# A change to a kernel

A Trainium2 kernel in raw Bass. Each change is traced through the code before it is run; then its result is given, and at the end why.

## The inputs

From the reference program:

~~~python
D_MODEL = 1024
BATCH = 1
SEQ = 4096
DEPTH = 1
DEC_BATCH = 8
DEC_SEQ = 16
PAST_LEN = 1024
CHUNK = 64
SSD_WIDTH = D_MODEL // 2
SSD_HEAD_DIM = 64
SSD_HEADS = SSD_WIDTH // SSD_HEAD_DIM
SSD_GROUPS = 2
SSD_HEADS_PER_GROUP = SSD_HEADS // SSD_GROUPS
SSD_STATE = 128
CONV_WIDTH = 4
CONV_DIM = SSD_WIDTH + 2 * SSD_GROUPS * SSD_STATE
GMLP_WIDTH = D_MODEL - SSD_WIDTH
GMLP_GROUPS = 8
GMLP_GROUP_DIM = GMLP_WIDTH // GMLP_GROUPS
GMLP_CHUNK = 128
IN_PROJ = SSD_WIDTH + CONV_DIM + SSD_HEADS + 2 * GMLP_WIDTH
N_EXPERT_GROUPS = 4
EXPERTS_PER_GROUP = 8
N_EXPERTS = N_EXPERT_GROUPS * EXPERTS_PER_GROUP
TOP_K_IN_GROUP = 2
D_EXPERT = 256
MOE_BLOCK = 128
EPS = 1e-6
kernel_name = "hybrid_ssd_gmlp_hmoe_stream_step"
~~~

The reference program's inputs, by name, type and shape:

~~~text
x_prompt: float32 [1, 4096, 1024]
x_sample: float32 [8, 16, 1024]
cache_conv: float32 [1, 8, 3, 1024]
state_ssm: float32 [1, 8, 8, 64, 128]
norm1_g: float32 [1, 1024]
w_in: float32 [1, 1024, 2568]
conv_w: float32 [1, 4, 1024]
conv_b: float32 [1, 1024]
dt_bias: float32 [1, 8]
a_log: float32 [1, 8]
d_skip: float32 [1, 8]
ssm_norm_g: float32 [1, 512]
ln_v_g: float32 [1, 512]
ln_v_b: float32 [1, 512]
w_spatial: float32 [1, 8, 128, 128]
b_spatial: float32 [1, 8, 128]
w_out: float32 [1, 1024, 1024]
norm2_g: float32 [1, 1024]
w_router_group: float32 [1, 1024, 4]
b_router_group: float32 [1, 4]
w_router_expert: float32 [1, 1024, 32]
b_router_expert: float32 [1, 32]
w_gate: float32 [1, 32, 1024, 256]
w_up: float32 [1, 32, 1024, 256]
w_down: float32 [1, 32, 256, 1024]
final_norm_g: float32 [1024]
~~~

## The kernel

This version passes the check below. Parts that the changes do not touch are left out, as marked.

~~~python
from contextlib import ExitStack
import concourse.bass as bass
from concourse import mybir
F32 = mybir.dt.float32
I32 = mybir.dt.int32
U32 = mybir.dt.uint32
ALU = mybir.AluOpType
ACT = mybir.ActivationFunctionType
AX = mybir.AxisListType
P = 128
D = 1024
KD = D // P
SEQ = 4096
NP = SEQ // P
NT = NP + 1
T = NT * P
SB, SL = 8, 16
# ... lines 18 to 25 left out
NG, EG = 4, 8
NE = NG * EG
DE = 256
NR = NG + NE
# ... lines 30 to 35 left out
NBLK = 2 * T // P + NE
EPS = 1e-6
ARTANH = (2.000000007681758, 0.6666632164140268, 0.40024595229739224, 0.27965157758356346, 0.28157778304302755)
BIG = 1e30
class Steps:
    def __init__(self, eng, sem, fence=lambda n, k: None):
        self.eng, self.sem, self.base, self.n, self.fence = eng, sem, 0, 0, fence
    def inc(self, ins):
        self.n += 1
        ins.then_inc(self.sem, 1)
    def wait(self):
        self.eng.wait_ge(self.sem, self.base + self.n)
        self.fence(self.base, 0)
    def link(self, ins):
        self.inc(ins)
        self.wait()
    def loop_begin(self, per_turn):
        self.before, self.per_turn = self.base + self.n, per_turn
    def loop_at(self, turn):
        self.base, self.n = turn * self.per_turn + self.before, 0
    def loop_end(self, turns):
        assert self.n == self.per_turn, (self.n, self.per_turn)
        self.base, self.n = self.before + turns * self.per_turn, 0
def after(eng, sem, n):
    if isinstance(n, int) and n <= 0:
        return
    eng.wait_ge(sem, n)
DVE_TURN, POOL_TURN = 102, 32
def build(nc, x_prompt, x_sample, cache_conv, state_ssm, norm1_g, w_in, conv_w, conv_b, dt_bias, a_log,
# ... lines 65 to 68 left out
    with ctx:
        def sb(name, shape, dt=F32):
            return ctx.enter_context(nc.sbuf_tensor(name, shape, dt))
        def ps(name, shape):
            return ctx.enter_context(nc.psum_tensor(name, shape, F32))
        def sem(name):
            return ctx.enter_context(nc.semaphore(name))
        x2_d = nc.dram_tensor("x2_rows", [T, D], F32).ap()
        h2_d = nc.dram_tensor("h2_rows", [T, D], F32).ap()
        ys_d = nc.dram_tensor("expert_rows", [NBLK * P, D], F32).ap()
        slot_d = nc.dram_tensor("slot_tokens", [NE * T, 1], I32).ap()
        ARENA = KD * INP
        arena = sb("arena", [P, ARENA])
        w_in_sb = arena[:, :].rearrange("p (k n) -> p k n", k=KD)
        w_out_sb = sb("w_out_sb", [P, KD, D])
        ident = sb("ident", [P, P])
# ... lines 85 to 88 left out
        ones = sb("ones", [P, P])
        row_s = sb("row_s", [P, SB])
        iota_g = sb("iota_g", [P, NG])
        iota_e = sb("iota_e", [P, NE])
        neg_half = sb("neg_half", [P, 2])
# ... lines 94 to 99 left out
        aneg_b = sb("aneg_b", [P, H])
        rb_b = sb("rb_b", [P, NR])
# ... lines 102 to 108 stand in the diff
        hT = [sb(f"hT{u}", [P, KD, P]) for u in range(2)]
        xbc = sb("xbc", [P, CD])
# ... lines 111 to 123 left out
        tmp = sb("tmp", [P, W])
        ycat = sb("ycat", [P, D])
# ... lines 126 to 132 stand in the diff
        e_in = sb("e_in", [P, 3 * H])
        e_out = sb("e_out", [P, 3 * H])
        bn6 = sb("bn6", [P, 6])
        mv = sb("mv", [P, 2])
        sq = sb("sq", [P, 4])
        rs = sb("rs", [P, 8])
        lgs = sb("lgs", [P, NR])
        rt = sb("rt", [P, 16])
        gex = sb("gex", [P, NG + 1])
        gexo = sb("gexo", [P, NG + 1])
        eqt = sb("eqt", [P, NE])
        em = sb("em", [P, NE])
        oh = sb("oh", [P, 3, NE])
        rk = sb("rk", [P, NE])
        carry = sb("carry", [P, NE])
# ... lines 148 to 159 stand in the diff
        SS = ps("SS", [P, 2, 512])
        YB = ps("YB", [P, 512])
        MB = ps("MB", [P, 512])
        dt_p, acs_p, tot_p = MB[:, 0:H], MB[:, H:2 * H], MB[:, 2 * H:3 * H]
# ... lines 164 to 170 stand in the diff
            dt_done dt_read lg_read cb_read rank_read dtneg_ready dtexp_ready dtrec_ready dt_ready trid_ready acs_done bcast_done
# ... lines 172 to 183 stand in the diff
        win_loaded = [sem(f"win_loaded{k}") for k in range(2)]
        const_loaded, ws_loaded, wout_loaded = sem("const_loaded"), sem("ws_loaded"), sem("wout_loaded")
        slots_zeroed, scattered = sem("slots_zeroed"), sem("scattered")
# ... lines 187 to 200 stand in the diff
        x2_tiles = x2_d.rearrange("(t p) d -> t p d", p=P)
        h2_tiles = h2_d.rearrange("(t p) d -> t p d", p=P)
        ys_tiles = ys_d.rearrange("(t p) d -> t p d", p=P)
        def at_tile(tiles, t):
            if isinstance(t, int):
                return tiles[t, :, :]
            return tiles[bass.ds(t, 1), :, :].rearrange("a p d -> (a p) d")
# ... lines 208 to 211 left out
        used = [0]
        def take(n):
            used[0] += n
            assert used[0] <= ARENA, used[0]
            return arena[:, used[0] - n:used[0]]
# ... lines 217 to 223 left out
        xT_s = take(CB * SB * (SL + CW - 1)).rearrange("p (b q l) -> p b q l", b=CB, q=SB)
        cache_sb = take(CD)
        adt_e = take(W)
        st_dec = take(4 * SB)
# ... lines 228 to 244 stand in the diff
            return ap.rearrange("p a b -> p (a b)")
        class Turn:
# ... lines 247 to 253 left out
        def over_tiles(eng, turn, steps=None, per_turn=0):
            turn(Turn(0, 0))
            turn(Turn(0, 1))
            last = NP // 2 - 2
# ... lines 258 to 268 left out
        def transpose8(pe, src, waits, done):
# ... lines 270 to 277 left out
        def project(pe, u, out, col, n, done, waits):
# ... lines 279 to 283 left out
        def pe_turn(pe, tn):
# ... lines 285 to 291 left out
            before = (lambda b: [("xT_out", 3 + b)]) if tn.first else \
# ... lines 293 to 443 left out
            nc.tensor.transpose(MB[:, 0:NROW], rows[0:NROW, :], ident[0:NROW, 0:NROW]).then_inc(s["cols_full"], 1)
# ... lines 445 to 591 left out
        V = nc.vector
# ... lines 593 to 596 left out
        def dve_turn(dve, st, tn):
# ... lines 598 to 610 left out
            for w in range(CW - 1, -1, -1):
                for c in range(CB):
                    if tn.sample:
                        src, dst = xT_s[:, c, :, w:w + SL], xc[:, c, :].rearrange("p (q l) -> p q l", q=SB)
                    else:
                        src, dst = xT[:, c, w:w + P], xc[:, c, :]
                    if w == CW - 1:
                        ins = V.tensor_scalar(dst, src, tap[:, w, c:c + 1], cols[:, R_CBIAS + c:R_CBIAS + c + 1], ALU.mult, ALU.add)
                    else:
                        ins = V.scalar_tensor_tensor(out=dst, in0=src, scalar=tap[:, w, c:c + 1], in1=dst, op0=ALU.mult, op1=ALU.add)
# ... lines 621 to 640 left out
            for g in range(G):
                ins = V.tensor_tensor(dec[:, half(g), :], dec[:, half(g), :],
# ... lines 643 to 687 left out
                V.tensor_tensor(x_res[u][:, c], x_res[u][:, c], PB[b][:, :], ALU.add).then_inc(s["x2_half"], 1)
# ... lines 689 to 750 left out
            V.tensor_tensor(carry[:, :], carry[:, :], cnt_p, ALU.add).then_inc(s["rank_read"], 1)
# ... lines 752 to 768 left out
        def dve_sample_masks(dve, st):
# ... lines 770 to 775 left out
            for g in range(G):
                ins = V.tensor_tensor(bmask[:, g, :, :],
# ... lines 778 to 789 left out
                V.tensor_tensor(o, o, SS[:, 1, :].rearrange("p (q n) -> p q n", q=4), ALU.add).then_inc(s["smp_new"], 1)
# ... lines 791 to 800 left out
            V.tensor_copy(cols[:, :], MB[:, 0:NROW]).then_inc(s["cols_out"], 1)
# ... lines 802 to 819 left out
        def fence(n, k):
            if not isinstance(n, int):
                nc.gpsimd.tensor_tensor(spare[:, k:k + 1], neg_half[:, 0:1], neg_half[:, 0:1], ALU.mult)
# ... lines 823 to 825 left out
        def pool_turn(pool, st, tn):
# ... lines 827 to 839 left out
            root(pool, st, rs[:, 2:4], sq[:, 2:4], 1.0 / 256, 2).then_inc(s["yr_ready"], 1)
# ... lines 841 to 845 left out
            if isinstance(i, int) and i == NP - 1:
                pool.wait_ge(s["dt_done"], NT)
                nc.gpsimd.memset(ws_nat[:, :, :], 0.0).then_inc(s["smp_zero"], 1)
            pool.wait_ge(s["x2sq_ready"], i + 1)
            fence(i, 1)
            root(pool, st, rs[:, 1:2], sq[:, 1:2], 1.0 / D, 1).then_inc(s["x2r_ready"], 1)
        def pool_v(pool, st, t):
            pool.wait_ge(s["bn_ready"], t + 1)
            fence(t, 1)
            root(pool, st, rs[:, 4:5], mv[:, 1:2], 1.0, 1).then_inc(s["vr_ready"], 1)
# ... lines 856 to 875 left out
        def pool_scatter(pool, i):
# ... lines 877 to 880 left out
            for k in range(2):
                nc.gpsimd.indirect_dma_start(out=slot_d[:, :], out_offset=bass.IndirectOffsetOnAxis(ap=slots[:, k:k + 1], axis=0),
                                             in_=slots[:, 2:3], in_offset=None).then_inc(scattered, 16)
        def pool_phase1(pool):
            g = nc.gpsimd
            st = Steps(pool, pool_step, fence)
# ... lines 887 to 893 stand in the diff
            st.link(g.memset(slot_zero[:], 0))
            select(ident[:], ident[:], ALU.not_equal, 1.0, 0, [[-1, P]], 1)
            select(tri[:], ones[:], ALU.is_ge, 0.0, 0, [[1, P]], -1)
            select(stri[:], ones[:], ALU.is_gt, 0.0, 0, [[1, P]], -1)
# ... lines 898 to 900 left out
            select(q_of, ones[:].rearrange("p (q l) -> p q l", q=SB), ALU.is_ge, 0.0, 0, [[-SL, SB], [0, SL]], 1)
            select(q_of, q_of, ALU.is_ge, 0.0, SL - 1, [[SL, SB], [0, SL]], -1)
# ... lines 903 to 913 stand in the diff
                if t == 1:
                    pool.wait_ge(s["x_scaled"], 1)
                root(pool, st, rs[:, 0:1], sq[:, 0:1], 1.0 / D, 1).then_inc(s["xr_ready"], 1)
# ... lines 917 to 920 left out
        def sp_turn(sp, tn):
            i, j, u = tn.i, tn.j, tn.u
            v = 1 - u
            if tn.next3:
                sp.wait_ge(s["xT_full"], 2 * (i + 2))
                sp.dma_start(x_in[v][:, :], input_tile(i + 3)).then_inc(x_loaded[v], 16)
            if tn.prev:
                sp.wait_ge(s["h2_ready"], i)
                sp.dma_start(at_tile(x2_tiles, i - 1), x_res[v][:, :]).then_inc(x2_stored, 16)
                sp.dma_start(at_tile(h2_tiles, i - 1), h2[:, :]).then_inc(h2_stored, 16)
# ... lines 931 to 936 stand in the diff
                sp.wait_ge(s["dt_done"], NT)
                sp.dma_start(cache_sb[0:SB * (CW - 1), :], cache_conv.rearrange("a q l c -> (a q l) c")).then_inc(smp_cache_loaded, 16)
# ... lines 939 to 943 left out
            if tn.sample:
                sp.wait_ge(s["xbc1_out"], NT)
                for k in range(CW - 1):
                    sp.dma_start(conv_sample[0, :, k, :], xbc[SL - CW + 1 + k::SL, :]).then_inc(convs_stored, 16)
                sp.wait_ge(s["v_ready"], NT)
                sp.dma_start(gmlp_v_sample.rearrange("a q l c -> (a q l) c"), gv[:, :]).then_inc(vs_stored, 16)
            if tn.end:
                sp.wait_ge(s["smp_new"], 8)
                sp.dma_start(ssm_sample.rearrange("a q (b h) d n -> (h d) (a q) b n", b=4), st_old).then_inc(ssm_stored, 16)
                sp.wait_ge(s["stateT_out"], 1)
                sp.dma_start(ssm_prompt.rearrange("a q (b h) d n -> (h d) (a q b) n", b=4),
                             tmp[:, :].rearrange("p (b n) -> p b n", b=4)).then_inc(ssm_stored, 16)
        def sp_phase1(sp):
            for u in range(2):
                sp.dma_start(x_in[u][:, :], input_tile(u)).then_inc(x_loaded[u], 16)
            def row(dst, src):
                sp.dma_start(dst, src).then_inc(const_loaded, 16)
                count[0] += 1
            count = [0]
# ... lines 963 to 983 left out
            sp.dma_start(x_res[0][:, :], input_tile(0)).then_inc(res_loaded[0], 16)
            sp.dma_start(w_out_sb[:, :, :], w_out[0, :, :].rearrange("(k p) n -> p k n", p=P)).then_inc(wout_loaded, 16)
            sp.wait_ge(s["xT_full"], 2)
            sp.dma_start(x_in[0][:, :], input_tile(2)).then_inc(x_loaded[0], 16)
            sp.wait_ge(s["consts"], 1)
            for k in range(8):
                sp.dma_start(slot_d.rearrange("(c p n) a -> c p (n a)", c=8, p=P)[k, :, :], slot_zero[:, :]).then_inc(slots_zeroed, 16)
            over_tiles(sp, lambda tn: sp_turn(sp, tn))
        TAB_OFF, TAB_SLOT, TAB_WAIT = 0, 1, 2
# ... lines 993 to 1035 stand in the diff
            pk = flat(pickk[:, :, :])
            st.link(V.tensor_copy(pickk[:, :, :], picks[:, :, 0:2]))
            st.link(V.tensor_tensor(pos_t, over_t(iota_e[:, :]), pk.rearrange("p (t a) -> p t a", a=1).broadcast_to(shape2), ALU.is_equal))
# ... lines 1039 to 1042 left out
        def sp_phase2(sp):
            def load(e, slot):
                w = SLOT[slot]
                gup = w[:, 0:KD * 2 * DE].rearrange("p (k n) -> p k n", k=KD)
                dn = w[:, KD * 2 * DE:].rearrange("p (k n) -> p k n", k=2)
                def of(x):
                    return x[0, e, :, :] if isinstance(e, int) else x[0, bass.ds(e, 1), :, :].rearrange("a k n -> (a k) n")
# ... lines 1050 to 1101 stand in the diff
            after(pe, s["hb_ready"], b - 1)
            for k in range(KD):
# ... lines 1104 to 1273 stand in the diff
            pe_phase1(pe)
            pe_phase2(pe)
# ... lines 1276 to 1294 stand in the diff
            sp_phase2(sp)
            sp_phase3(sp)
# ... lines 1297 to 1312 left out
    for i, shape in enumerate(_OUTS):
# ... lines 1314 to 1317 left out
~~~

## The check

Each version is built for the chip and then run in the instruction-level simulator with its race detector on. The run must end, and the outputs must be finite and agree with the reference within bounds. A version can fail by a data race, a semaphore race, a deadlock, NaN or inf, wrong values, a read of memory that it has not written, or a refusal by the build. The simulator fills memory that was never written with NaN and refuses most reads of bytes that still belong to an earlier tile. The race detector takes semaphore waits and drains, with what follows from them, as order. Queue order serves between TensorE's matmuls and transposes, except in the row-tile case below; on another engine it does not order a compute instruction's write after an earlier compute instruction's read, whatever the distance. It also counts as data races, when nothing orders them, two engines on one PSUM bank and 32-partition quadrant, reads included; two matmuls from different row tiles of one tiling mode into one bank and quadrant; and two Pool instructions in which different Q7 cores both read or both write the same 16 partitions, the cores being counted from each operand's start partition. A wait on an engine's compute instruction covers its earlier compute instructions. Most reads of SBUF or PSUM bytes last written under another tensor's name are refused, padding included.

## Change 1, to the kernel above

~~~diff
--- before.py
+++ after.py
@@ -102,7 +102,6 @@
         wr_sb = sb("wr_sb", [P, KD, NR])
         wsT = sb("wsT", [P, H, P])
         slot_zero = sb("slot_zero", [P, NE * T // P // 8], I32)
-        iota_b = sb("iota_b", [P, NBLK])
         cols = sb("cols", [P, NROW])
         x_in = [sb(f"x_in{u}", [P, D]) for u in range(2)]
         x_res = [sb(f"x_res{u}", [P, D]) for u in range(2)]
@@ -126,7 +125,8 @@
         tT = sb("tT", [P, KD, P])
         h2 = sb("h2", [P, D])
         rows = h2[0:NROW, 0:P]
-        iota_i = ycat[:, 0:NR + 1 + NBLK].bitcast(I32)
+        iota_i = ycat[:, 0:NR + 1].bitcast(I32)
+        slots32 = ycat[:, 0:NE].bitcast(I32)
         dt_t = sb("dt_t", [P, H])
         adt = sb("adt", [P, H])
         dtw = sb("dtw", [P, 8, H])
@@ -148,12 +148,13 @@
         slots = sb("slots", [P, 3], I32)
         spare = sb("spare", [P, 4])
         picks = sb("picks", [P, NT, 6])
-        pend_i = sb("pend_i", [P, NE], I32)
-        tab = sb("tab", [P, 3, NBLK], I32)
+        pend_i = sb("pend_i", [P, P], I32)
+        tab = sb("tab", [P, 4, P], I32)
+        misc = sb("misc", [P, 1], I32)
+        tcol = sb("tcol", [P, 5])
+        tok0 = sb("tok0", [P, 1])
         rowpos = sb("rowpos", [P, NT, 2], I32)
         idx = [sb(f"idx{u}", [P, 1], I32) for u in range(2)]
-        fidx = [sb(f"fidx{u}", [P, 2], I32) for u in range(2)]
-        wts = sb("wts", [P, 2])
         hb2 = [gv[:, 0:DE], gv[:, DE:2 * DE]]
         PB = [ps(f"PB{u}", [P, 512]) for u in range(2)]
         TB = [ps(f"TB{u}", [P, 4, P]) for u in range(2)]
@@ -164,7 +165,7 @@
         cb_p = MB[:, 32:32 + G * P]
         lg_p, rk_p, cnt_p = MB[:, 288:288 + NR], MB[:, 324:324 + NE], MB[:, 356:356 + NE]
         sd_p = MB[:, 400:400 + 4 * SB]
-        names = """started consts w_scaled eout_a cols_full cols_out ws_full ws_out states_zero
+        names = """consts w_scaled eout_a cols_full cols_out ws_full ws_out
             xsq_ready xr_ready x_scaled xT_full xT_out
             proj0 proj1 proj_gv proj_gu proj_z xbc0_out xbc1_out gv_out gu_out z_out
             xbcT_full xbcT_out halo_saved conv_done zs_ready xc_ready cb_done xb_full xb_out
@@ -172,12 +173,12 @@
             ein_ready eout_ready seg_done decay_ready dec_ready xw_ready
             mixed_done bn_ready vr_ready v_ready ycat_hi
             ydiag_done yoff_done states_done state_ready gated_ready ysq_ready yr_ready ycat_ready
-            ycT_full ycT_out out0 out1 x2_half x2_ready x2sq_ready x2r_ready h2_ready
+            ycT_full ycT_out out0 out1 x2_half x2sq_ready x2r_ready h2_ready
             h2T_full h2T_out logits_done gexin_ready gexout_ready pick_ready rank_done slots_ready
             smp_zero smp_cache_T smp_cache_out smp_ws_T smp_ws_out smp_st_T smp_st_out smp_masks smp_dec_full
             smp_dec_out smp_new stateT_full stateT_out
-            fenced tables gx_T gx_out0 gx_out1 gu_full silu_out hb_ready hbT_full hbT_out dn_full dn_out0 dn_out1
-            idx_free fin_idx fin_sq fin_r fin_out""".split()
+            tab_cols tab_rows tab_half fenced tables gx_T gx_out0 gx_out1 gu_full silu_out hb_ready hbT_full hbT_out dn_full dn_out0 dn_out1
+            fin_add fin_idx fin_sq fin_r fin_out""".split()
         s = {n: sem(n) for n in names}
         x_loaded = [sem(f"x_loaded{u}") for u in range(2)]
         res_loaded = [sem(f"res_loaded{u}") for u in range(2)]
@@ -187,14 +188,14 @@
         x2_stored, h2_stored = sem("x2_stored"), sem("h2_stored")
         convp_stored, convs_stored, vs_stored, ssm_stored = (sem(n) for n in ("convp_stored", "convs_stored", "vs_stored", "ssm_stored"))
         smp_cache_loaded, smp_st_loaded, smp_ws_loaded = sem("smp_cache_loaded"), sem("smp_st_loaded"), sem("smp_ws_loaded")
-        w_loaded = sem("w_loaded")
+        w_loaded, ys_filled = sem("w_loaded"), sem("ys_filled")
         idx_loaded = [sem(f"idx_loaded{u}") for u in range(2)]
         gathered = [sem(f"gathered{u}") for u in range(2)]
         ys_stored = [sem(f"ys_stored{u}") for u in range(2)]
-        fx_loaded = [sem(f"fx_loaded{u}") for u in range(2)]
-        fy_gathered = [sem(f"fy_gathered{u}") for u in range(2)]
+        fx_loaded = [sem(f"fx_loaded{r}") for r in range(4)]
+        fy_gathered = [sem(f"fy_gathered{r}") for r in range(4)]
         fy_stored = [sem(f"fy_stored{u}") for u in range(2)]
-        gf_loaded, fin_w, fin_one, fin_add, pool_fin = (sem(n) for n in ("gf_loaded", "fin_w", "fin_one", "fin_add", "pool_fin"))
+        gf_loaded, fin_w, fin_one, pool_fin = (sem(n) for n in ("gf_loaded", "fin_w", "fin_one", "pool_fin"))
         dve_step, pool_step = sem("dve_step"), sem("pool_step")
         x_tiles = x_prompt.rearrange("a (t p) d -> (a t) p d", p=P)
         y_tiles = y_prompt.rearrange("a (t p) d -> (a t) p d", p=P)
@@ -228,17 +229,17 @@
         used[0] = 0
         WSLOT = KD * 2 * DE + 2 * D
         SLOT = [take(WSLOT) for _ in range(2)]
-        cmp_t = take(NBLK * NE).rearrange("p (b e) -> p b e", e=NE)
-        tab_i = take(2 * NE).bitcast(I32)
-        tab_f = take(2 * NBLK).rearrange("p (a b) -> p a b", a=2)
-        tab_b = take(NBLK).bitcast(I32)
         pickk = take(2 * NT).rearrange("p (t a) -> p t a", a=2)
         pos_t = take(2 * NT * NE).rearrange("p (t e) -> p t e", e=NE)
         used[0] = 0
-        y_row = [[take(D) for _ in range(2)] for _ in range(2)]
+        FB = 4
+        y_row = [[take(D) for _ in range(2)] for _ in range(FB)]
+        x_row = [take(D) for _ in range(FB)]
         fin_o = [take(D) for _ in range(2)]
         gf_b = take(D)
         fin_s = take(D)
+        fidx = [take(2).bitcast(I32) for _ in range(FB)]
+        wts = [take(2) for _ in range(FB)]
         def half(b):
             return slice(4 * b, 4 * b + 4)
         def flat(ap):
@@ -887,7 +888,7 @@
             def select(out, in_, op, fill, base, pattern, mult):
                 st.link(g.affine_select(out=out, in_=in_, compare_op=op, fill=fill, base=base, pattern=pattern,
                                         channel_multiplier=mult))
-            g.memset(neg_half[:], -0.5).then_inc(s["started"], 1)
+            st.inc(g.memset(neg_half[:], -0.5))
             st.inc(g.memset(ident[:], 0.0))
             st.inc(g.memset(ones[:], 1.0))
             st.inc(g.memset(row_s[:], 1.0))
@@ -903,11 +904,10 @@
             st.link(g.tensor_tensor(tri_s[:], tri[:], blk_s[:], ALU.mult))
             st.inc(g.iota(iota_i[:, 0:NG], pattern=[[1, NG]], base=-NG, channel_multiplier=0))
             st.inc(g.iota(iota_i[:, NG:NR], pattern=[[1, NE]], base=-NE, channel_multiplier=0))
-            st.inc(g.iota(iota_i[:, NR:NR + 1], pattern=[[1, 1]], base=0, channel_multiplier=1))
-            st.link(g.iota(iota_i[:, NR + 1:], pattern=[[1, NBLK]], base=0, channel_multiplier=0))
+            st.link(g.iota(iota_i[:, NR:NR + 1], pattern=[[1, 1]], base=0, channel_multiplier=1))
             st.inc(g.tensor_copy(iota_g[:], iota_i[:, 0:NG]))
             st.inc(g.tensor_copy(iota_e[:], iota_i[:, NG:NR]))
-            st.inc(g.tensor_copy(iota_b[:], iota_i[:, NR + 1:]))
+            st.inc(g.tensor_copy(tok0[:], iota_i[:, NR:NR + 1]))
             g.tensor_copy(tok_id[:], iota_i[:, NR:NR + 1]).then_inc(s["consts"], 1)
             for t in range(2):
                 pool.wait_ge(s["xsq_ready"], t + 1)
@@ -931,6 +931,8 @@
             if tn.next:
                 after(sp, x2_stored, 16 * i)
                 sp.dma_start(x_res[v][:, :], input_tile(i + 1)).then_inc(res_loaded[v], 16)
+            if tn.next:
+                sp.dma_start(at_tile(ys_tiles, 2 * T // P + i), at_tile(x_tiles, i)).then_inc(ys_filled, 16)
             if isinstance(i, int) and i == NP - 1:
                 sp.wait_ge(s["xbc1_out"], NP)
                 sp.dma_start(conv_prompt[0, 0, :, :], xbc[P - CW + 1:, :]).then_inc(convp_stored, 16)
@@ -993,43 +995,69 @@
         hTb = xdt[:, 0:2 * P].rearrange("p (k t) -> p k t", k=2)
         silu_g = [ycat[:, 0:DE], ycat[:, DE:2 * DE]]
         YBv = YB[:, 0:2 * P].rearrange("p (k t) -> p k t", k=2)
-        def over_blocks(eng, turn):
-            turn(0, 0, False)
-            turn(0, 1, False)
-            last = NBLK // 2 - 1
-            with eng.Fori(1, last) as j:
-                turn(j, 0, False)
-                turn(j, 1, False)
-            turn(last, 0, False)
-            turn(last, 1, True)
+        SURE = 2 * T // P // 2
+        def entry(eng, row, at, low, high):
+            return eng.value_load(tab[0:1, row, bass.ds(at, 1)], min_val=low, max_val=high)
+        def pairs_used(eng):
+            return eng.value_load(misc[0:1, 0:1], min_val=SURE, max_val=NBLK // 2)
+        def over_pairs(eng, pair):
+            used = pairs_used(eng)
+            pair(0)
+            with eng.Fori(1, SURE) as j:
+                pair(j)
+            with eng.Fori(SURE, NBLK // 2) as j:
+                with eng.If(j < used):
+                    pair(j)
+            return used
         def dve_tables(dve, st):
-            cnt, nb, pend, pstart = eqt[:, :], em[:, :], oh[:, 0, :], oh[:, 1, :]
-            st.link(V.tensor_scalar(tab_i[:, 0:NE], carry[:, :], float(P - 1), None, ALU.add))
-            st.link(V.tensor_scalar(tab_i[:, NE:2 * NE], tab_i[:, 0:NE], 7, None, ALU.logical_shift_right))
-            st.link(V.tensor_copy(nb, tab_i[:, NE:2 * NE]))
+            nb, some, pend, pstart, nth = (eqt[:, :], em[:, :], oh[:, 0, :], oh[:, 1, :], oh[:, 2, :])
+            ni = slots32[:, 0:NE]
+            col = [rt[:, c:c + 1] for c in range(12)]
+            block, ebase, kth, start, place, last = col[0:6]
+            st.link(V.tensor_scalar(ni, carry[:, :], float(P - 1), None, ALU.add))
+            st.link(V.tensor_scalar(ni, ni, 7, None, ALU.logical_shift_right))
+            st.link(V.tensor_copy(nb, ni))
+            st.inc(V.tensor_scalar(some, nb, 1.0, None, ALU.min))
             st.link(V.tensor_tensor_scan(out=pend, data0=ones[:, 0:NE], data1=nb, initial=0.0, op0=ALU.mult, op1=ALU.add))
+            st.link(V.memset(some[:, 0:1], 1.0))
             st.inc(V.tensor_tensor(pstart, pend, nb, ALU.subtract))
-            st.link(V.tensor_scalar(pend_i[:, :], pend, 1.0, None, ALU.add))
-            shape = [P, NBLK, NE]
-            def over_b(x):
-                return x.rearrange("p (a e) -> p a e", a=1).broadcast_to(shape)
-            def over_e(x):
-                return x.rearrange("p (b a) -> p b a", a=1).broadcast_to(shape)
-            st.link(V.tensor_tensor(cmp_t, over_b(pend), over_e(iota_b[:, :]), ALU.is_le))
-            st.link(V.tensor_reduce(tab_f[:, 0, :], cmp_t, AX.X, ALU.add))
-            st.link(V.tensor_scalar(tab_f[:, 0, :], tab_f[:, 0, :], float(NE - 1), float(-NE), ALU.min, ALU.add))
-            st.link(V.tensor_tensor(cmp_t, over_b(iota_e[:, :]), over_e(tab_f[:, 0, :]), ALU.is_equal))
-            st.link(V.tensor_tensor(cmp_t, cmp_t, over_b(pstart), ALU.mult))
-            st.link(V.tensor_reduce(tab_f[:, 1, :], cmp_t, AX.X, ALU.add))
-            st.link(V.tensor_tensor(tab_f[:, 1, :], iota_b[:, :], tab_f[:, 1, :], ALU.subtract))
-            st.link(V.tensor_scalar(tab_f[:, 1, :], tab_f[:, 1, :], float(T // P - 1), float(P), ALU.min, ALU.mult))
-            st.link(V.scalar_tensor_tensor(out=tab_f[:, 1, :], in0=tab_f[:, 0, :], scalar=float(T), in1=tab_f[:, 1, :],
-                                           op0=ALU.mult, op1=ALU.add))
-            st.inc(V.tensor_scalar(tab[:, TAB_OFF, :], tab_f[:, 1, :], float(NE * T), None, ALU.add))
-            st.inc(V.tensor_scalar(tab[:, TAB_WAIT, :], tab_f[:, 0, :], float(NE + 1), 48.0, ALU.add, ALU.mult))
-            st.link(V.tensor_scalar(tab_b[:, :], tab_f[:, 0, :], float(NE), None, ALU.add))
-            st.link(V.tensor_scalar(tab_b[:, :], tab_b[:, :], 1, None, ALU.bitwise_and))
-            V.tensor_scalar(tab[:, TAB_SLOT, :], tab_b[:, :], float(WSLOT), None, ALU.mult).then_inc(s["tables"], 1)
+            st.link(V.tensor_tensor_scan(out=nth, data0=ones[:, 0:NE], data1=some, initial=0.0, op0=ALU.mult, op1=ALU.add))
+            cmp = rk[:, :]
+            st.link(V.tensor_scalar(cmp, pend, tok0[:, :], None, ALU.is_le))
+            st.inc(V.tensor_reduce(ebase, cmp, AX.X, ALU.add))
+            st.link(V.tensor_tensor(cmp, cmp, some, ALU.mult))
+            st.inc(V.tensor_reduce(kth, cmp, AX.X, ALU.add))
+            st.link(V.tensor_scalar(last, nth[:, NE - 1:NE], -1.0, None, ALU.add))
+            st.inc(V.tensor_tensor(kth, kth, last, ALU.min))
+            st.link(V.tensor_scalar(ebase, ebase, float(NE - 1), float(-NE), ALU.min, ALU.add))
+            st.link(V.tensor_scalar(cmp, iota_e[:, :], ebase, None, ALU.is_equal))
+            st.link(V.tensor_tensor(cmp, cmp, pstart, ALU.mult))
+            st.link(V.tensor_reduce(start, cmp, AX.X, ALU.add))
+            st.link(V.tensor_tensor(place, tok0[:, :], start, ALU.subtract))
+            st.link(V.tensor_scalar(place, place, float(T // P - 1), float(P), ALU.min, ALU.mult))
+            st.inc(V.scalar_tensor_tensor(out=place, in0=ebase, scalar=float(T), in1=place, op0=ALU.mult, op1=ALU.add))
+            st.link(V.tensor_copy(ni[:, 0:1], kth))
+            st.link(V.tensor_scalar(ni[:, 0:1], ni[:, 0:1], 1, None, ALU.bitwise_and))
+            st.inc(V.tensor_scalar(tcol[:, 0:1], place, float(NE * T), None, ALU.add))
+            st.inc(V.tensor_scalar(tcol[:, 1:2], ni[:, 0:1], float(WSLOT), None, ALU.mult))
+            st.inc(V.tensor_scalar(tcol[:, 2:3], kth, 1.0, 48.0, ALU.add, ALU.mult))
+            st.link(V.tensor_scalar(cmp, nth, tok0[:, :], None, ALU.is_le))
+            st.link(V.tensor_reduce(start, cmp, AX.X, ALU.add))
+            st.link(V.tensor_scalar(tcol[:, 3:4], start, float(NE - 1), None, ALU.min))
+            st.inc(V.tensor_scalar(last, tok0[:, :], 1.0, None, ALU.add))
+            st.wait()
+            st.link(V.tensor_scalar(cmp, nth, last, None, ALU.is_le))
+            st.link(V.tensor_tensor(cmp, cmp, pend, ALU.mult))
+            st.link(V.tensor_reduce(start, cmp, AX.X, ALU.max))
+            V.tensor_scalar(tcol[:, 4:5], start, 1.0, None, ALU.add).then_inc(s["tab_cols"], 1)
+            st.link(V.tensor_scalar(misc[:, :], pend[:, NE - 1:NE], 1.0, None, ALU.add))
+            st.link(V.tensor_scalar(misc[:, :], misc[:, :], 1, None, ALU.logical_shift_right))
+            dve.wait_ge(s["tab_rows"], 1)
+            V.tensor_copy(tab[0:1, :, :], MB[0:1, :].rearrange("p (a b) -> p a b", a=4)).then_inc(s["tab_half"], 1)
+            dve.wait_ge(s["tab_rows"], 2)
+            V.tensor_copy(pend_i[0:1, :], MB[0:1, 0:P]).then_inc(s["tables"], 1)
+        def dve_rows_of_picks(dve, st):
+            pstart = oh[:, 1, :]
             shape2 = [P, 2 * NT, NE]
             def over_t(x):
                 return x.rearrange("p (a e) -> p a e", a=1).broadcast_to(shape2)
@@ -1050,52 +1078,51 @@
                 sp.dma_start(gup[:, :, 0:DE], of(w_gate).rearrange("(k p) n -> p k n", p=P)).then_inc(w_loaded, 16)
                 sp.dma_start(gup[:, :, DE:], of(w_up).rearrange("(k p) n -> p k n", p=P)).then_inc(w_loaded, 16)
                 sp.dma_start(dn, of(w_down).rearrange("(k p) n -> p k n", p=P)).then_inc(w_loaded, 16)
+            def load_kth(k, slot):
+                load(entry(sp, 3, k, 0, NE - 1), slot)
             sp.wait_ge(ssm_stored, 32)
             sp.wait_ge(s["smp_new"], 8)
             load(0, 0)
+            sp.wait_ge(s["tables"], 1)
             sp.wait_ge(w_loaded, 48)
-            load(1, 1)
-            sp.wait_ge(s["tables"], 1)
+            load_kth(1, 1)
             with sp.Fori(1, NE // 2) as m:
                 for c in range(2):
-                    e = 2 * m + c
-                    before = sp.value_load(pend_i[0:1, bass.ds(e - 2, 1)], min_val=1, max_val=NBLK + 1)
-                    sp.wait_ge(w_loaded, 48 * e)
+                    k = 2 * m + c
+                    expert = entry(sp, 3, k, 0, NE - 1)
+                    before = sp.value_load(pend_i[0:1, bass.ds(k - 2, 1)], min_val=1, max_val=NBLK + 1)
+                    sp.wait_ge(w_loaded, 48 * k)
                     sp.wait_ge(s["dn_full"], before)
-                    load(e, c)
+                    load(expert, c)
         def pool_phase2(pool):
+            pool.wait_ge(s["tables"], 1)
             pool.wait_ge(scattered, 32 * NT)
             pool.wait_ge(h2_stored, 16 * NT)
-            pool.wait_ge(s["tables"], 1)
-            def numbers(b, u, j):
-                off = pool.value_load(tab[0:1, TAB_OFF, bass.ds(b, 1)], min_val=0, max_val=(NE - 1) * T + T - P)
-                pool.dma_start(idx[u][:, :], slot_d[bass.ds(off, P), :]).then_inc(idx_loaded[u], 16)
-            def turn(j, u, last):
-                b = 2 * j + u
-                if not last:
-                    numbers(b + 1, 1 - u, j)
-                pool.wait_ge(idx_loaded[u], 16 * (j + 1))
-                after(pool, s["gx_T"], 2 * (b - 1))
-                after(pool, s["fenced"], b)
-                nc.gpsimd.tensor_tensor(spare[:, 1:2], neg_half[:, 0:1], neg_half[:, 0:1], ALU.mult).then_inc(s["fenced"], 1)
-                nc.gpsimd.indirect_dma_start(out=x_in[u][:, :], out_offset=None, in_=h2_d[:, :],
-                                             in_offset=bass.IndirectOffsetOnAxis(ap=idx[u][:, 0:1], axis=0)).then_inc(gathered[u], 16)
-                pool.wait_ge(gathered[u], 16 * (j + 1))
-            numbers(0, 0, 0)
-            over_blocks(pool, turn)
-        def pe_rows(pe, u, j):
-            b = 2 * j + u
+            def gather(p):
+                offs = [entry(pool, TAB_OFF, 2 * p + u, 0, NE * T - P) for u in range(2)]
+                for u in range(2):
+                    after(pool, gathered[u], 16 * p)
+                    pool.dma_start(idx[u][:, :], slot_d[bass.ds(offs[u], P), :]).then_inc(idx_loaded[u], 16)
+                for u in range(2):
+                    b = 2 * p + u
+                    pool.wait_ge(idx_loaded[u], 16 * (p + 1))
+                    after(pool, s["gx_T"], 2 * (b - 1))
+                    after(pool, s["fenced"], b)
+                    nc.gpsimd.tensor_tensor(spare[:, 1:2], neg_half[:, 0:1], neg_half[:, 0:1], ALU.mult).then_inc(s["fenced"], 1)
+                    nc.gpsimd.indirect_dma_start(out=x_in[u][:, :], out_offset=None, in_=h2_d[:, :],
+                                                 in_offset=bass.IndirectOffsetOnAxis(ap=idx[u][:, 0:1], axis=0)).then_inc(gathered[u], 16)
+            gather(0)
+            return over_pairs(pool, lambda j: gather(j + 1))
+        def pe_rows(pe, b, u, j):
             pe.wait_ge(gathered[u], 16 * (j + 1))
             for k in range(2):
                 after(pe, s[f"gx_out{k}"], b)
                 for c in range(4):
-                    x = x_in[u][:, (4 * k + c) * P:(4 * k + c + 1) * P]
-                    mm = nc.tensor.transpose(TB[k][:, c, :], x, ident[:])
+                    mm = nc.tensor.transpose(TB[k][:, c, :], x_in[u][:, (4 * k + c) * P:(4 * k + c + 1) * P], ident[:])
                 mm.then_inc(s["gx_T"], 1)
-        def pe_gate_up(pe, u, j):
-            b = 2 * j + u
-            slot = pe.value_load(tab[0:1, TAB_SLOT, bass.ds(b, 1)], min_val=0, max_val=WSLOT)
-            ready = pe.value_load(tab[0:1, TAB_WAIT, bass.ds(b, 1)], min_val=48, max_val=48 * NE)
+        def pe_gate_up(pe, b, u):
+            slot = entry(pe, TAB_SLOT, b, 0, WSLOT)
+            ready = entry(pe, TAB_WAIT, b, 48, 48 * NE)
             pe.wait_ge(w_loaded, ready)
             for k in range(2):
                 pe.wait_ge(s[f"gx_out{k}"], b + 1)
@@ -1104,170 +1131,218 @@
                 mm = nc.tensor.matmul(PB[u][:, :], hT[u][:, k, :], arena[:, bass.ds(slot + k * 2 * DE, 2 * DE)],
                                       start=k == 0, stop=k == KD - 1)
             mm.then_inc(s["gu_full"], 1)
+        def pe_table_rows(pe):
+            pe.wait_ge(s["tab_cols"], 1)
+            pe.wait_ge(s["rank_read"], NT)
+            for c in range(4):
+                mm = nc.tensor.transpose(MB[0:1, c * P:(c + 1) * P], tcol[:, c:c + 1], ident[:])
+            mm.then_inc(s["tab_rows"], 1)
+            pe.wait_ge(s["tab_half"], 1)
+            nc.tensor.transpose(MB[0:1, 0:P], tcol[:, 4:5], ident[:]).then_inc(s["tab_rows"], 1)
         def pe_phase2(pe):
+            pe_table_rows(pe)
+            pe.wait_ge(s["stateT_out"], 1)
             pe.wait_ge(s["tables"], 1)
-            pe.wait_ge(s["stateT_out"], 1)
             pe.wait_ge(s["h2T_out"], 2 * NT)
             pe.wait_ge(s["h2_ready"], NT)
-            pe.wait_ge(s["smp_new"], 8)
-            def turn(j, u, last):
-                b = 2 * j + u
-                nj, nu = (j, 1) if u == 0 else (j + 1, 0)
-                if not last:
-                    pe_rows(pe, nu, nj)
-                    pe_gate_up(pe, nu, nj)
-                pe.wait_ge(s["hb_ready"], b + 1)
-                after(pe, s["hbT_out"], b)
-                for k in range(2):
-                    mm = nc.tensor.transpose(YBv[:, k, :], hb2[u][:, k * P:(k + 1) * P], ident[:])
-                mm.then_inc(s["hbT_full"], 1)
-                slot = pe.value_load(tab[0:1, TAB_SLOT, bass.ds(b, 1)], min_val=0, max_val=WSLOT)
-                pe.wait_ge(s["hbT_out"], b + 1)
-                for n in range(2):
-                    after(pe, s[f"dn_out{n}"], b)
+            def pair(j):
+                for u in range(2):
+                    b = 2 * j + u
+                    nj, nu = (j, 1) if u == 0 else (j + 1, 0)
+                    pe_gate_up(pe, 2 * nj + nu, nu)
+                    pe.wait_ge(s["hb_ready"], b + 1)
+                    after(pe, s["hbT_out"], b)
                     for k in range(2):
-                        mm = nc.tensor.matmul(SS[:, n, :], hTb[:, k, :],
-                                              arena[:, bass.ds(slot + KD * 2 * DE + k * D + n * 512, 512)],
-                                              start=k == 0, stop=k == 1)
-                mm.then_inc(s["dn_full"], 1)
-            pe_rows(pe, 0, 0)
+                        mm = nc.tensor.transpose(YBv[:, k, :], hb2[u][:, k * P:(k + 1) * P], ident[:])
+                    mm.then_inc(s["hbT_full"], 1)
+                    pe_rows(pe, b + 2, u, j + 1)
+                    slot = entry(pe, TAB_SLOT, b, 0, WSLOT)
+                    pe.wait_ge(s["hbT_out"], b + 1)
+                    for n in range(2):
+                        after(pe, s[f"dn_out{n}"], b)
+                        for k in range(2):
+                            mm = nc.tensor.matmul(SS[:, n, :], hTb[:, k, :],
+                                                  arena[:, bass.ds(slot + KD * 2 * DE + k * D + n * 512, 512)],
+                                                  start=k == 0, stop=k == 1)
+                    mm.then_inc(s["dn_full"], 1)
+            pe_rows(pe, 0, 0, 0)
+            pe_rows(pe, 1, 1, 0)
             pe_gate_up(pe, 0, 0)
-            over_blocks(pe, turn)
+            over_pairs(pe, pair)
         def act_phase2(act):
             act.wait_ge(x2_stored, 16 * NT)
+            act.wait_ge(ys_filled, 16 * NP)
+            act.wait_ge(s["tables"], 1)
             def rows0(b, u):
                 act.wait_ge(s["gx_T"], 2 * b + 1)
                 after(act, s["gu_full"], b - 1)
                 nc.scalar.activation(hT[u][:, half(0), :], TB[0][:, :, :], ACT.Copy).then_inc(s["gx_out0"], 1)
-            def turn(j, u, last):
-                b = 2 * j + u
-                if not last:
-                    rows0(b + 1, 1 - u)
+            def silu(b, u):
                 act.wait_ge(s["gu_full"], b + 1)
                 after(act, s["hb_ready"], b - 1)
                 nc.scalar.activation(silu_g[u], PB[u][:, 0:DE], ACT.Silu).then_inc(s["silu_out"], 1)
-                act.wait_ge(s["hbT_full"], b + 1)
-                after(act, s["dn_full"], b + 1)
-                nc.scalar.activation(hTb, YBv, ACT.Copy).then_inc(s["hbT_out"], 1)
-                act.wait_ge(s["dn_full"], b + 2)
-                after(act, ys_stored[u], 16 * j)
-                nc.scalar.activation(x_res[u][:, 0:512], SS[:, 0, :], ACT.Copy).then_inc(s["dn_out0"], 1)
-                act.wait_ge(s["dn_out1"], b + 1)
-                act.wait_ge(s["dn_out0"], b + 1)
-                act.dma_start(at_tile(ys_tiles, b), x_res[u][:, :]).then_inc(ys_stored[u], 16)
+            def pair(j):
+                for u in range(2):
+                    b = 2 * j + u
+                    act.wait_ge(s["hbT_full"], b + 1)
+                    after(act, s["dn_full"], b + 1)
+                    nc.scalar.activation(hTb, YBv, ACT.Copy).then_inc(s["hbT_out"], 1)
+                    silu(b + 1, 1 - u)
+                    rows0(b + 2, u)
+                    act.wait_ge(s["dn_full"], b + 2)
+                    after(act, ys_stored[u], 16 * j)
+                    nc.scalar.activation(x_res[u][:, 0:512], SS[:, 0, :], ACT.Copy).then_inc(s["dn_out0"], 1)
+                    act.wait_ge(s["dn_out1"], b + 1)
+                    act.wait_ge(s["dn_out0"], b + 1)
+                    act.dma_start(at_tile(ys_tiles, b), x_res[u][:, :]).then_inc(ys_stored[u], 16)
             rows0(0, 0)
-            over_blocks(act, turn)
+            rows0(1, 1)
+            silu(0, 0)
+            return over_pairs(act, pair)
         def dve_phase2(dve):
             def rows1(b, u):
                 dve.wait_ge(s["gx_T"], 2 * b + 2)
                 after(dve, s["gu_full"], b - 1)
                 V.tensor_copy(hT[u][:, half(1), :], TB[1][:, :, :]).then_inc(s["gx_out1"], 1)
-            def turn(j, u, last):
-                b = 2 * j + u
-                if not last:
-                    rows1(b + 1, 1 - u)
+            def gate(b, u):
                 dve.wait_ge(s["silu_out"], b + 1)
                 after(dve, s["hbT_full"], b - 1)
                 V.tensor_tensor(hb2[u], silu_g[u], PB[u][:, DE:], ALU.mult).then_inc(s["hb_ready"], 1)
-                dve.wait_ge(s["dn_full"], b + 2)
-                after(dve, ys_stored[u], 16 * j)
-                V.tensor_copy(x_res[u][:, 512:], SS[:, 1, :]).then_inc(s["dn_out1"], 1)
+            def pair(j):
+                for u in range(2):
+                    b = 2 * j + u
+                    gate(b + 1, 1 - u)
+                    rows1(b + 2, u)
+                    dve.wait_ge(s["dn_full"], b + 2)
+                    after(dve, ys_stored[u], 16 * j)
+                    V.tensor_copy(x_res[u][:, 512:], SS[:, 1, :]).then_inc(s["dn_out1"], 1)
             dve.wait_ge(x2_stored, 16 * NT)
+            dve.wait_ge(s["tables"], 1)
             rows1(0, 0)
-            over_blocks(dve, turn)
+            rows1(1, 1)
+            gate(0, 0)
+            return over_pairs(dve, pair)
+        LAST = NP // FB
         def over_out(eng, turn):
-            turn(0, 0)
-            turn(0, 1)
-            with eng.Fori(1, NP // 2) as j:
-                turn(j, 0)
-                turn(j, 1)
-            turn(NP // 2, 0)
+            for r in range(FB):
+                turn(0, r)
+            with eng.Fori(1, LAST) as q:
+                for r in range(FB):
+                    turn(q, r)
+            turn(LAST, 0)
+        def ahead(q, r, n):
+            q, r = q + (r + n) // FB, (r + n) % FB
+            if isinstance(q, int) and FB * q + r > NP:
+                return None
+            return q, r
+        def whole(eng, used):
+            eng.wait_ge(s["gx_T"], 4 * used + 4)
+            eng.wait_ge(s["dn_full"], 2 * used + 1)
         def sp_phase3(sp):
-            sp.wait_ge(s["dn_full"], NBLK + 1)
+            whole(sp, pairs_used(sp))
+            sp.wait_ge(w_loaded, 48 * NE)
             sp.dma_start(gf_b, final_norm_g.rearrange("(a n) -> a n", a=1).broadcast_to([P, D])).then_inc(gf_loaded, 16)
-            for u in range(2):
-                sp.wait_ge(s["gx_T"], 2 * NBLK)
-                sp.dma_start(x_in[u][:, :], x2_tiles[u, :, :]).then_inc(fx_loaded[u], 16)
-            def turn(j, u):
-                t = 2 * j + u
+            def load(q, r):
+                sp.dma_start(x_row[r], at_tile(x2_tiles, FB * q + r)).then_inc(fx_loaded[r], 16)
+            for r in range(FB):
+                load(0, r)
+            def turn(q, r):
+                t = FB * q + r
                 sp.wait_ge(s["fin_out"], t + 1)
                 known = isinstance(t, int)
                 out = y_sample.rearrange("b l d -> (b l) d") if known and t == NP else at_tile(y_tiles, t)
-                sp.dma_start(out, fin_o[u]).then_inc(fy_stored[u], 16)
-                if not known or t + 2 <= NP:
-                    sp.dma_start(x_in[u][:, :], at_tile(x2_tiles, t + 2)).then_inc(fx_loaded[u], 16)
-            turn(0, 0)
-            turn(0, 1)
-            with sp.Fori(1, NP // 2 - 1) as j:
-                turn(j, 0)
-                turn(j, 1)
-            for t in range(NP - 2, NT):
-                turn(t // 2, t % 2)
+                sp.dma_start(out, fin_o[r % 2]).then_inc(fy_stored[r % 2], 16)
+                if not isinstance(q, int) or ahead(q, r, FB):
+                    load(q + 1, r)
+            for r in range(FB):
+                turn(0, r)
+            with sp.Fori(1, LAST - 1) as q:
+                for r in range(FB):
+                    turn(q, r)
+            for t in range(NP - FB, NT):
+                turn(t // FB, t % FB)
             for u in range(2):
                 sp.wait_ge(fy_stored[u], 16 * (NP // 2 + 1 - u))
             for sm, n in ((convp_stored, 1), (convs_stored, CW - 1), (vs_stored, 1), (ssm_stored, 2), (x2_stored, NT), (h2_stored, NT)):
                 sp.wait_ge(sm, 16 * n)
-        def pool_phase3(pool, st):
+        def pool_phase3(pool, used):
+            whole(pool, used)
             for u in range(2):
-                pool.wait_ge(ys_stored[u], 16 * (NBLK // 2))
-            def turn(j, u):
-                t = 2 * j + u
+                pool.wait_ge(gathered[u], 16 * used + 16)
+                pool.wait_ge(ys_stored[u], 16 * used)
+            fence(used, 3)
+            def gather(q, r):
+                t = FB * q + r
                 pool.wait_ge(s["fin_idx"], t + 1)
-                after(pool, s["fin_out"], t - 1)
+                after(pool, s["fin_add"], t - FB + 1)
                 fence(t, 2)
                 for k in range(2):
-                    nc.gpsimd.indirect_dma_start(out=y_row[u][k], out_offset=None, in_=ys_d[:, :],
-                                                 in_offset=bass.IndirectOffsetOnAxis(ap=fidx[u][:, k:k + 1], axis=0)).then_inc(fy_gathered[u], 16)
-                if isinstance(t, int) and t == 0:
-                    return
-                pool_r(t - 1)
-            def pool_r(t):
+                    nc.gpsimd.indirect_dma_start(out=y_row[r][k], out_offset=None, in_=ys_d[:, :],
+                                                 in_offset=bass.IndirectOffsetOnAxis(ap=fidx[r][:, k:k + 1], axis=0)).then_inc(fy_gathered[r], 16)
+            def turn(q, r):
+                t = FB * q + r
+                nxt = ahead(q, r, FB - 1)
+                if nxt:
+                    gather(*nxt)
+                o = r % 2
                 pool.wait_ge(s["fin_sq"], t + 1)
                 fence(t, 1)
-                nc.gpsimd.tensor_scalar(rs[:, 0:1], sq[:, 0:1], 1.0 / D, EPS, ALU.mult, ALU.add).then_inc(pool_fin, 1)
+                nc.gpsimd.tensor_scalar(rs[:, o:o + 1], sq[:, o:o + 1], 1.0 / D, EPS, ALU.mult, ALU.add).then_inc(pool_fin, 1)
                 pool.wait_ge(pool_fin, t + 1)
-                nc.gpsimd.tensor_tensor(rs[:, 0:1], rs[:, 0:1], neg_half[:, 0:1], ALU.pow).then_inc(s["fin_r"], 1)
+                nc.gpsimd.tensor_tensor(rs[:, o:o + 1], rs[:, o:o + 1], neg_half[:, 0:1], ALU.pow).then_inc(s["fin_r"], 1)
+            for r in range(FB - 1):
+                gather(0, r)
             over_out(pool, turn)
-            pool_r(NP)
-        def act_phase3(act):
-            def turn(j, u):
-                t = 2 * j + u
-                act.wait_ge(fin_add, t + 1)
-                nc.scalar.activation(fin_s, x_in[u][:, :], ACT.Square, accum_out=sq[:, 0:1]).then_inc(s["fin_sq"], 1)
+        def act_phase3(act, used):
+            def turn(q, r):
+                t = FB * q + r
+                act.wait_ge(s["fin_add"], t + 1)
+                after(act, s["fin_r"], t - 1)
+                nc.scalar.activation(fin_s, x_row[r], ACT.Square, accum_out=sq[:, r % 2:r % 2 + 1]).then_inc(s["fin_sq"], 1)
                 act.wait_ge(s["fin_sq"], t + 1)
             over_out(act, turn)
-        def dve_phase3(dve):
-            def turn(j, u):
-                t = 2 * j + u
+        def dve_phase3(dve, used):
+            def prepare(q, r):
+                t = FB * q + r
                 known = isinstance(t, int)
-                dve.wait_ge(fx_loaded[u], 16 * (j + 1))
-                dve.wait_ge(fy_gathered[u], 32 * (j + 1))
-                if not known or t + 2 <= NP:
-                    src = rowpos[:, t + 2, :] if known else rowpos[:, bass.ds(t + 2, 1), :].rearrange("p a c -> p (a c)")
-                    V.tensor_copy(fidx[u][:, :], src).then_inc(s["fin_idx"], 1)
+                src = rowpos[:, t, :] if known else rowpos[:, bass.ds(t, 1), :].rearrange("p a c -> p (a c)")
+                V.tensor_copy(fidx[r], src).then_inc(s["fin_idx"], 1)
                 w = picks[:, t, 4:6] if known else picks[:, bass.ds(t, 1), 4:6].rearrange("p a c -> p (a c)")
-                after(dve, s["fin_out"], t)
-                V.tensor_copy(wts[:, :], w).then_inc(fin_w, 1)
+                V.tensor_copy(wts[r], w).then_inc(fin_w, 1)
+            def turn(q, r):
+                t = FB * q + r
                 dve.wait_ge(fin_w, t + 1)
-                V.scalar_tensor_tensor(out=x_in[u][:, :], in0=y_row[u][0], scalar=wts[:, 0:1], in1=x_in[u][:, :],
+                dve.wait_ge(fx_loaded[r], 16 * (q + 1))
+                dve.wait_ge(fy_gathered[r], 32 * (q + 1))
+                V.scalar_tensor_tensor(out=x_row[r], in0=y_row[r][0], scalar=wts[r][:, 0:1], in1=x_row[r],
                                        op0=ALU.mult, op1=ALU.add).then_inc(fin_one, 1)
+                if not (isinstance(t, int) and t == 0):
+                    scale(*ahead(q - 1, r, FB - 1))
                 dve.wait_ge(fin_one, t + 1)
-                V.scalar_tensor_tensor(out=x_in[u][:, :], in0=y_row[u][1], scalar=wts[:, 1:2], in1=x_in[u][:, :],
-                                       op0=ALU.mult, op1=ALU.add).then_inc(fin_add, 1)
+                V.scalar_tensor_tensor(out=x_row[r], in0=y_row[r][1], scalar=wts[r][:, 1:2], in1=x_row[r],
+                                       op0=ALU.mult, op1=ALU.add).then_inc(s["fin_add"], 1)
+                dve.wait_ge(s["fin_add"], t + 1)
+                if not isinstance(q, int) or ahead(q, r, FB):
+                    prepare(q + 1, r)
+            def scale(q, r):
+                t = FB * q + r
+                o = r % 2
                 dve.wait_ge(s["fin_r"], t + 1)
-                after(dve, fy_stored[u], 16 * j)
-                V.scalar_tensor_tensor(out=fin_o[u], in0=x_in[u][:, :], scalar=rs[:, 0:1], in1=gf_b,
+                count = 2 * q + r // 2
+                after(dve, fy_stored[o], 16 * count)
+                V.scalar_tensor_tensor(out=fin_o[o], in0=x_row[r], scalar=rs[:, o:o + 1], in1=gf_b,
                                        op0=ALU.mult, op1=ALU.mult).then_inc(s["fin_out"], 1)
             dve.wait_ge(gf_loaded, 16)
-            for u in range(2):
-                V.tensor_copy(fidx[u][:, :], rowpos[:, u, :]).then_inc(s["fin_idx"], 1)
-            turn(0, 0)
-            turn(0, 1)
-            with dve.Fori(1, NP // 2 - 1) as j:
-                turn(j, 0)
-                turn(j, 1)
-            for t in range(NP - 2, NT):
-                turn(t // 2, t % 2)
+            for r in range(FB):
+                prepare(0, r)
+            for r in range(FB):
+                turn(0, r)
+            with dve.Fori(1, LAST - 1) as q:
+                for r in range(FB):
+                    turn(q, r)
+            for t in range(NP - FB, NT):
+                turn(t // FB, t % FB)
+            scale(LAST, 0)
         block = ctx.enter_context(nc.Block())
         @block.tensor
         def _(pe):
@@ -1276,19 +1351,17 @@
         @block.scalar
         def _(act):
             act_phase1(act)
-            act_phase2(act)
-            act_phase3(act)
+            act_phase3(act, act_phase2(act))
         @block.vector
         def _(dve):
             st = dve_phase1(dve)
             dve_tables(dve, st)
-            dve_phase2(dve)
-            dve_phase3(dve)
+            dve_rows_of_picks(dve, st)
+            dve_phase3(dve, dve_phase2(dve))
         @block.gpsimd
         def _(pool):
             st = pool_phase1(pool)
-            pool_phase2(pool)
-            pool_phase3(pool, st)
+            pool_phase3(pool, pool_phase2(pool))
         @block.sync
         def _(sp):
             sp_phase1(sp)
~~~

### Trace

**Step 1. Inventory.**
- The `iota_b` buffer goes. `iota_i` shrinks to `NR + 1` columns of `ycat`, and `slots32` views `ycat[:, 0:NE]`.
- `pend_i` becomes [P,128] and `tab` [P,4,128]. `misc`, `tcol`, `tok0` are new. `fidx` and `wts` move into `arena`.
- Semaphores: `started`, `states_zero`, `x2_ready`, `idx_free` go. `tab_cols`, `tab_rows`, `tab_half`, `ys_filled` come. `fx_loaded` and `fy_gathered` become rings of four.
- Phase 3 arena carve: four-deep `y_row` and `x_row`.
- Pool phase 1: the `neg_half` memset uses `st.inc`, and `tok0` is copied.
- SP turn: `x` tiles fill `ys_d` tiles 66 and up.
- `over_pairs` replaces `over_blocks`. `dve_tables` is rewritten on `eqt`, `em`, `oh`, `rk`, `rt`. Weight loads follow the k-th used expert.
- PE gains `pe_table_rows` through MB. Phase 2 is reordered, and phase 3 runs four deep.

**Step 2. Constants and ranges.** T = 33·128 = 4224, so `2 * T // P` = 66 and NBLK = 98. SURE = 33. A total of 66 to 97 blocks gives `misc` = (total + 1) >> 1, from 33 to 49, inside the bounds. The farthest table index is 2·49 + 1 = 99, below 128. The top offset is NE·T − P. `NP` fills of 128 rows reach tile 97, the last of `ys_d`, and ACT waits `ys_filled, 16 * NP` before storing. The left-out `Turn` decides `tn.next`; values 0 to 31 would match.

**Step 3. Table arithmetic.** Expert 0 is forced used by `memset(some[:, 0:1], 1.0)`, so the unconditional `load(0, 0)` agrees with k = 0. For block 0, `kth` = 0 when expert 0 has rows; the weight wait is (0 + 1)·48. If expert 0 is empty, pend[0] = 0 counts it and `kth` = 1, with slot 1 and wait 96. A later block uses `kth & 1`. `tcol[:, 3]` counts `nth <= k`, the index of the k-th used expert. `tcol[:, 4]` is the largest `pend` among the first k + 1 used experts, plus one. The values hold.

**Step 4. Table instructions on VectorE, one by one.** `Steps.inc` only adds a semaphore increment; `link` adds the increment and then waits. `some` is issued with `inc`, and the scan after it is linked, so the memset of `some[:, 0:1]` follows a wait covering both. `pstart` is `inc`; the `nth` scan reads `ones` and `some`, not `pstart`, and its link covers `pstart`.

Next come:
`st.link(V.tensor_scalar(cmp, pend, tok0[:, :], None, ALU.is_le))`
`st.inc(V.tensor_reduce(ebase, cmp, AX.X, ALU.add))`
`st.link(V.tensor_tensor(cmp, cmp, some, ALU.mult))`

Is the reduction's read of `cmp` finished before the multiplication writes `cmp`? `cmp` is `rk[:, :]`, [128,32] fp32, the same bytes in both. The reduce carries only an increment. The wait inside the third line's `link` is issued after the multiplication. The wait of the first line covers the comparison, not the reduce. With step count n after the comparison, the reduce makes n + 1 and the multiply n + 2; the only waits stand at n and n + 2. Nothing between asks for n + 1. The check says that queue order outside TensorE does not order a write after an earlier read, and neither a drain nor another engine's handshake stands between. The two accesses are unordered, on every schedule, since this block is straight-line.

**Step 5. Other pairs in the same block.** `reduce(kth, cmp)` is `inc`, but the linked `last` follows before `cmp` is written again. `tensor_tensor(kth, kth, last, ALU.min)` is `inc`, and the linked `ebase` line covers it before `ni[:, 0:1]` reads `kth`. `place` is `inc`, read after two links. The three `tcol` writes are `inc`, touch separate columns, and read finished values. The second writing of `last` comes after those waits and is followed by `st.wait()`. `start` is rewritten only after linked readers. Only step 4's pair is open.

**Step 6. Table transposes.** PE waits `tab_cols` 1; that VectorE increment covers the earlier column writes. Four transposes write MB[0:1, 0:512], one bank. VectorE copies after `tab_rows` 1, PE rewrites after `tab_half` 1, and VectorE copies again after `tab_rows` 2. Bank access alternates. The removed `smp_new` wait on PE is subsumed, as `tab_cols` comes after all VectorE phase 1 work in program order.

**Step 7. Phase 2 handshakes.** PE turn b = 0: `pe_gate_up(1)` needs `gx_out` 2, supplied by `rows0(1,1)` and `rows1(1,1)` in the prologue. It then needs `hb_ready` 1, from `gate(0, 0)`. `pe_rows(2)` needs `gathered[0]` 32, from Pool's `gather(1)`, which waits `gx_T` 2. ACT's `rows0(2)` waits `gu_full` 1 before overwriting `hT[0]`. Turn b = 40 is the same shifted by 40. At the last pair the extra rows of blocks 2·used and 2·used + 1 are transposed, giving `gx_T` 4·used + 4, as `whole` expects. No cycle appears.

**Step 8. Weight slots.** Load k waits `pend_i[k-2]`. A used k-2 gives that expert's end plus one, matching `dn_full`, which the waits of `b + 2` treat as offset by one. The final prefetched blocks reuse the last expert's slot, which a load could overwrite only if at most 30 experts were used; the input values are not printed, so this is at most a possible further race.

**Step 9. Phase 3.** The arena is rewritten after `whole` and `w_loaded, 48 * NE` on SP; VectorE enters through `gf_loaded`, Pool through `fin_idx`. For t = 4, `prepare(1, 0)` follows the wait `fin_add` 1, so `wts[0]` and `fidx[0]` are free. `rs` column t % 2 is rewritten after `fin_sq` t + 1, which follows `fin_add` t + 1, which VectorE issues after `scale(t - 1)`. At t = 32, `scale(LAST, 0)` ends the sequence. These orders close.

**Step 10. Forecast.** The certain fault is step 4's write of `cmp` behind an unwaited read by the preceding reduce, met in `dve_tables` before phase 2. It is an SBUF write-after-read race on VectorE. The slot hazard of step 8 is only possible and comes later. The race detector should be the first to object.

Verdict before the run: it fails with a data race (chance of passing: 12 in 100).

### Result

The version deadlocked.

~~~text
DeadlockException: Deadlock detected!
simulate(): machine quiescent with 5 timeline(s) still parked — deadlock:
  The program has branches, so an instruction said to be still to come may never run.
  Core 0: PL is stuck at I-7140 (RegisterAlu, just before kernel.py:823): fin_idx (Sem208) is 33 and must be >= 34. Everything found on this core that adds to it has run; DVE I-6091 (TensorCopy, kernel.py:1309) is the last in program order.
  Core 0: PE is stuck at I-7623 (EventSemaphore): barrier_Pool_Activation_PE_DVE_SP_release (Sem97) is 0 and must be >= 1. PL I-7630 (EventSemaphore) would add 4, but comes 27 instructions after I-7140, where PL is stuck.
  Core 0: DVE is stuck at I-6118 (EventSemaphore, just before kernel.py:1333): fin_r (Sem210) is 30 and must be >= 31. PL I-7111 (TensorTensor, kernel.py:1292) adds 1 on each pass of its loop, and PL is stuck in that loop at I-7140; 4 more instructions would add to it.
  Core 0: SP is stuck at I-7602 (DMACopy, kernel.py:1254): fin_out (Sem211) is 30 and must be >= 31. DVE I-6119 (TensorScalarPtr, kernel.py:1333) would add 1, but comes 1 instruction after I-6118, where DVE is stuck; 2 more instructions would add to it.
  Core 0: ACT is stuck at I-3665 (EventSemaphore, just before kernel.py:1301): fin_add (Sem207) is 31 and must be >= 32. DVE I-6121 (TensorScalarPtr, kernel.py:1322) would add 1, but comes 2 instructions after I-6118, where DVE is stuck; 1 more instruction would add to it.
~~~

## Trying a fix

The Pool line says that `fin_idx` is 33 and must be 34, with every adder run. `prepare` runs once per tile 0 to 32, so 33 is complete. In `pool_phase3`, `turn` gathers three tiles ahead. `over_out` runs `Fori(1, LAST)`, q = 1 to 7, with q symbolic, so `ahead` cannot return None. At tile 30 it asks for gather 33, which waits for 34. Pool never makes `fin_r` 31, which DVE awaits before `scale(30)`; SP, ACT and the PE barrier follow. The new look-ahead under the unpeeled loop set this off. The last group must have known indices, as in the SP and DVE loops; an extra `prepare` would pass the end of `rowpos`. Separately, step 4 of the trace names a printed write-after-read slip on `cmp`, mended by linking the reduction into `ebase`.

~~~diff
--- before.py
+++ after.py
@@ -1025,5 +1025,5 @@
             cmp = rk[:, :]
             st.link(V.tensor_scalar(cmp, pend, tok0[:, :], None, ALU.is_le))
-            st.inc(V.tensor_reduce(ebase, cmp, AX.X, ALU.add))
+            st.link(V.tensor_reduce(ebase, cmp, AX.X, ALU.add))
             st.link(V.tensor_tensor(cmp, cmp, some, ALU.mult))
             st.inc(V.tensor_reduce(kth, cmp, AX.X, ALU.add))
@@ -1227,8 +1227,9 @@
             for r in range(FB):
                 turn(0, r)
-            with eng.Fori(1, LAST) as q:
+            with eng.Fori(1, LAST - 1) as q:
                 for r in range(FB):
                     turn(q, r)
-            turn(LAST, 0)
+            for t in range(NP - FB, NT):
+                turn(t // FB, t % FB)
         def ahead(q, r, n):
             q, r = q + (r + n) // FB, (r + n) % FB
~~~

The loop now ends at tile 27. Tiles 28 to 32 have known indices, so gathers 31 and 32 are issued and 33 onward are dropped. Gather 32 waits for `fin_idx` 33, which DVE supplies at tile 28. ACT still covers 33 tiles. The link adds a wait without changing the step count. The peeled Pool turns issue no fence, as in the first group. A race that the deadlock hid is the main remaining risk. Chance of passing: 82 in 100.

The patched version passed the check.

The run confirms that known indices in Pool's last group suffice: all gathers find their `fin_idx` and phase 3 ends (the patched version was not run on a chip). The patch cures the deadlock and keeps the three-tile look-ahead; it only takes one trip out of the loop, from seven to six, so four more tiles are unrolled. The link after the reduction into `ebase` was not tested alone, so the run does not show that it was needed.

## Why change 1 failed

The rule that decides the case comes from the code and the message: a wait beyond all increments never passes. Before the change Pool's `turn` gathered its own tile, with `pool.wait_ge(s["fin_idx"], t + 1)`, and the last tile was 32. The wait therefore never asked for more than the 33 increments, and `Fori(1, NP // 2)` needed no bound on a look-ahead. A chip would hang too (not run): the debugging page of the Trainium skill lists unsatisfiable semaphore waits among the causes of hangs.

The trace in hindsight. Step 9 went wrong. It followed tiles 4 and 32 on VectorE and closed, without running Pool's `nxt = ahead(q, r, FB - 1)` on the last loop trip. Nor did it ask whether the bound in `ahead`, `isinstance(q, int) and FB * q + r > NP`, can act on a `q` from `Fori`.

Step 10's forecast, drawn from step 4, was wrong. The unwaited reduce and rewrite of `cmp` are as step 4 says, but no race was reported, and the run went on to stop in phase 3. By the stated check they should count as a race; the printed text does not explain why none was reported. The old table code linked each reduction before its `cmp_t` was rewritten. The patched version links this one too, so its pass does not settle the point.

Step 8's slot hazard, with at most 30 experts used, is counted rightly, but nothing printed tells whether a run met those counts. The patched version leaves those loads as they were.

To carry over. When a look-ahead is added inside a hardware loop, run the last symbolic trip by hand. A bound guarded by `isinstance(q, int)` does nothing there, so compare the largest wait value with the total increments.
